# A change to a kernel

A Trainium2 kernel in raw Bass. Each change is traced through the code before it is run; then its result is given, and at the end why.

## The inputs

From the reference program:

~~~python
D_MODEL = 1024
BATCH = 1
SEQ = 512
DEPTH = 2
DEC_BATCH = 8
DEC_SEQ = 16
PAST_LEN = 256
CHUNK = 64
N_A_LAYERS = DEPTH // 2
N_B_LAYERS = DEPTH - N_A_LAYERS
MLSTM_INNER = 2 * D_MODEL
MLSTM_HEADS = 4
MLSTM_HEAD_DIM = MLSTM_INNER // MLSTM_HEADS
QKV_BLOCK = 4
CONV_WIDTH = 4
MLA_HEADS = 8
QK_NOPE_DIM = 128
QK_ROPE_DIM = 64
V_HEAD_DIM = 128
KV_LORA_RANK = 256
Q_LORA_RANK = 384
MLA_GATE_WIDTH = MLA_HEADS * V_HEAD_DIM
MLA_SCALE = 1.0 / math.sqrt(QK_NOPE_DIM + QK_ROPE_DIM)
ROPE_BASE = 10000.0
Q_BLOCK = 128
EPS = 1e-6
kernel_name = "yoco_mlstm_mla_stream_step"
~~~

The reference program's inputs, by name, type and shape:

~~~text
x_prompt: float32 [1, 512, 1024]
x_sample: float32 [8, 16, 1024]
state_mlstm_C: float32 [1, 8, 4, 512, 512]
state_mlstm_n: float32 [1, 8, 4, 512]
state_mlstm_m: float32 [1, 8, 4]
state_mlstm_conv: float32 [1, 8, 3, 2048]
cache_mla_ckv: float32 [8, 256, 256]
cache_mla_kpe: float32 [8, 256, 64]
a_norm_w: float32 [1, 1024]
a_w_in: float32 [1, 1024, 4096]
a_conv_w: float32 [1, 4, 2048]
a_conv_b: float32 [1, 2048]
a_w_q: float32 [1, 512, 4, 4]
a_w_k: float32 [1, 512, 4, 4]
a_w_v: float32 [1, 512, 4, 4]
a_w_gates: float32 [1, 6144, 8]
a_b_gates: float32 [1, 8]
a_outnorm_w: float32 [1, 2048]
a_skip: float32 [1, 2048]
a_w_out: float32 [1, 2048, 1024]
kv_norm_w: float32 [1024]
kv_w_dkv: float32 [1024, 320]
kv_latent_norm_w: float32 [256]
kv_w_uk: float32 [256, 8, 128]
kv_w_uv: float32 [256, 8, 128]
b_norm_w: float32 [1, 1024]
b_w_in: float32 [1, 1024, 1408]
b_q_norm_w: float32 [1, 384]
b_w_uq: float32 [1, 384, 1536]
b_w_out: float32 [1, 1024, 1024]
final_norm_w: float32 [1024]
~~~

## The kernel

This version passes the check below. Parts that the changes do not touch are left out, as marked.

~~~python
import math
from contextlib import ExitStack
import concourse.bass as bass
from concourse import mybir
F32 = mybir.dt.float32
BF16 = mybir.dt.bfloat16
ACT = mybir.ActivationFunctionType
ALU = mybir.AluOpType
AX_X = mybir.AxisListType.X
P = 128
SEQ, STREAMS, STEP, PAST = 512, 8, 16, 256
T = SEQ + STREAMS * STEP
TT = T // P
NP = SEQ // P
HALF = T // 2
D = 1024
KD = D // P
INNER = 2 * D
NI = INNER // P
HEADS, HD = 4, 512
KH = HD // P
TAPS = 4
# ... lines 23 to 27 left out
LAT, ROPE, QLORA = 256, 64, 384
RT, QT = LAT // P, QLORA // P
AH = 8
PAIRS = AH // 2
# ... lines 32 to 34 left out
FAR = -1e30
SLOTS = 4
CS = 4
STEPS = 2 * KH
# ... lines 39 to 63 left out
    def value(self, ahead=0):
# ... lines 65 to 74 left out
    def up(self, sem, step=1):
        self.tally(sem, step).k += 1
        return step
    def skip(self, sem, n=1, step=1):
        self.tally(sem, step).k += n
    def all(self, sem, ahead=0, step=1):
        t = self.tally(sem, step)
        v = t.value(ahead)
        return v if t.j is not None or v > 0 else None
    def next(self, sem, step=1):
        v = self.all(sem, 1, step)
        self.skip(sem, 1, step)
        return v
# ... lines 88 to 101 left out
def program(nc, i, o):
    with ExitStack() as ctx:
# ... lines 104 to 110 left out
        work = [pb("work_a", 1024), pb("work_b", 1024)]
        bank = [pb(f"bank_{n}", 512) for n in range(4)]
# ... lines 113 to 117 left out
        def halves(buf):
            return buf[:, :].rearrange("p (a b) -> p a b", a=2)[:, :, 0:HALF]
        def two(ap):
            return ap.rearrange("p (a b) -> p a b", a=2)
        def sb(name, shape, dt=F32):
            return ctx.enter_context(nc.sbuf_tensor(name, shape, dt))
        ident = sb("ident", [P, P])
# ... lines 125 to 148 left out
        def take(*dims):
            return shaped(cut(math.prod(dims)), dims)
        def take16(*dims):
            return shaped(cut(math.prod(dims) // 2).bitcast(BF16), dims)
        class Buffers:
            def __init__(self, stage, fill, free, bfill, bfree):
                def raised(what, which):
                    return {n: sem(f"{stage}_{what}_{n}") for n in which}
                self.fill, self.free = raised("work_filled", fill), raised("work_emptied", free)
                self.bfill, self.bfree = raised("bank_filled", bfill), raised("bank_emptied", bfree)
        A = Buffers("A", (0, 1), (0, 1), (0, 2), (0, 2))
        G = Buffers("G", (0, 1), (), (0, 2, 3), (0,))
        C = Buffers("C", (0, 1), (0, 1), (), ())
        Dd = Buffers("D", (), (), (0,), ())
        Dd.fill, Dd.free = C.fill, C.free
        E = Buffers("E", (0, 1), (0, 1), range(4), range(4))
        F = Buffers("F", (0, 1), (0, 1), (), ())
        O = Buffers("O", (0, 1), (0, 1), (), ())
        H = Buffers("H", (0, 1), (), (2, 3), (2, 3))
        names = """const_in ones_ready squares root normed tap0 conv_done xcs_ready xc_kept tail_kept
# ... lines 169 to 186 stand in the diff
         pv_mm, norm_done, turn_mm, turn_out, pc_mm, pc_out, y_added) = (sem(n) for n in names)
        x_in = [sem(f"x_in{n}") for n in range(4)]
# ... lines 189 to 258 left out
        bmask = take(STREAMS + 2)
# ... lines 260 to 262 left out
        parity = take(2, P)
        later = take(2, P)
# ... lines 265 to 276 left out
        og = gate
        ckv = take(RT, T)
# ... lines 279 to 295 stand in the diff
        osT = take(RT, AH, STREAMS, STEP)
        q0 = top[0]
        csq = take(QT, T)
        top[0] = q0
        qs = take(3, STREAMS, AH, STEP)
# ... lines 301 to 305 left out
        pairw = take(17, P)
        uq = pairw[:, 0:9].rearrange("p (a b) c -> p a b c", a=3)
        uk = pairw[:, 9:13].rearrange("p (a b) c -> p a b c", a=2)
        ukt = pairw[:, 13:17].rearrange("p (a b) c -> p a b c", a=2)
# ... lines 310 to 318 stand in the diff
        out_sq = [take(SEQ) for _ in range(2)]
        sample_sq = take(KD, P)
# ... lines 321 to 349 left out
            return PROJ * h + (KH if h else PROJ)
        def key_kept(h, j):
# ... lines 352 to 357 stand in the diff
            return xin[s][:, PROMPT_X:XPW].rearrange("p (b w) -> p b w", w=HIST + STEP)[:, :, tap:tap + n]
        @block.sync
        def _(sp):
# ... lines 361 to 367 left out
            sp.dma_start(vec[:], i["vec"]).then_inc(vec_in, c.up(vec_in, 16))
# ... lines 369 to 372 left out
            for dst, name in [(wv_c, "wv"), (wk_c[:], "wk"), (bdmask[:], "bdmask")]:
                sp.dma_start(dst, i[name]).then_inc(base_in, c.up(base_in, 16))
# ... lines 375 to 413 left out
            def stage_b(h):
                for n in range(STEPS):
# ... lines 416 to 428 left out
                    if n == 1:
                        if h:
                            sp.wait_ge(y_ready, 2 * h)
                        sp.dma_start(zh, chunks(z_dram, h, slice(0, T))).then_inc(hz_in, 16)
                    if n == 6:
# ... lines 434 to 437 left out
                        else:
                            sp.dma_start(x1, i["x"]).then_inc(x1_in, c.up(x1_in, 16))
# ... lines 440 to 442 left out
            for dst, src in ((o["s_n"], n_t), (o["p_n"], p_n), (o["m"], m_out[0:HEADS])):
                sp.dma_start(dst, src).then_inc(out_done, c.up(out_done, 16))
            for s in range(CS):
                sp.wait_ge(c_out[s], 16 * HEADS * STEPS // CS)
            for s in range(2):
# ... lines 448 to 454 stand in the diff
                    load_weight((m + 1) * SLOTS + 2 * NI + s, s, C.fill[s // 2] if s % 2 == 0 else None)
            c.rounds(KD // 2, stage_c)
            at = 2 * NI + 2 * KD + SLOTS
            load_weight(at + 0, 0, Dd.fill[0])
            load_weight(at + 1, 1, Dd.fill[1])
            load_weight(at + 2, 2, Dd.fill[0])
            sp.dma_start(pairw, i["pairw"][0]).then_inc(pair_in, c.up(pair_in, 16))
# ... lines 462 to 466 left out
            sp.wait_ge(kpe_ready, c.next(kpe_ready))
            sp.dma_start(o["kpe"], kpe[0:ROPE]).then_inc(out_done, c.up(out_done, 16))
# ... lines 469 to 499 left out
        def _(pe):
            c = Counts(pe)
            mm = nc.tensor.matmul
            def tokens(buf, lhs, rhs, first, last):
                for a in range(2):
                    done = mm(halves(buf)[:, a, :], lhs, rhs[:, a * HALF:(a + 1) * HALF], start=first, stop=last)
                return done
# ... lines 507 to 628 left out
            def scores(h, t):
                if t == 0:
                    pe.wait_ge(q_out, (KH + 1) * (h + 1))
                    pe.wait_ge(k_kept, KH * (h + 1))
                    if h:
                        pe.wait_ge(bc_out, h + 1)
                        pe.wait_ge(small_out, 2 * h)
                if h and t >= 2:
                    pe.wait_ge(score_out, TT * h + t - 1)
                q0 = t * P
                for q in range(KH):
                    last = mm(score_bank(h, t), k_t[:, q, q0:q0 + P], xc[:, h * KH + q, q0:q0 + WID[t]],
                              start=q == 0, stop=q == KH - 1)
                    if q == KH - 1:
                        last.then_inc(score_mm, 1)
                    if t == 0:
                        old_sum(h, q)
                    elif h and t >= 2 and t - 2 + q < NP:
                        key_sum(t - 2, t - 2 + q)
# ... lines 648 to 717 left out
            def turn(h, t, steps):
                pe.wait_ge(norm_done, TT * h + t + 1)
                pe.wait_ge(upd_done, 4 * steps - 3)
                if TT * h + t:
                    pe.wait_ge(turn_out, TT * h + t)
                for q in range(KH):
                    last = nc.tensor.transpose(bank[0][:, q * P:(q + 1) * P], hn[t % 2][:, q * P:(q + 1) * P], ident[:])
                last.then_inc(turn_mm, 1)
# ... lines 726 to 832 left out
            last.then_inc(G.bfill[2], c.up(G.bfill[2]))
# ... lines 834 to 838 left out
            def mean_square(sq_tiles, n):
# ... lines 840 to 844 left out
                last.then_inc(G.bfill[3], c.up(G.bfill[3]))
            project(Dd, 1, weights(1), xk, KD)
            project(Dd, 0, weights(2), xk, KD)
            pe.wait_ge(normed, c.all(normed, ahead=KD))
# ... lines 849 to 857 stand in the diff
            mean_square(csq, QT)
            project(Dd, 1, weights(3), xb, KD)
            pe.wait_ge(root, c.next(root))
            pe.wait_ge(lat_ready, c.next(lat_ready))
            for r in range(RT):
                last = nc.tensor.transpose(bank[0][:, r * P:(r + 1) * P], ckv[:, r, SEQ:T], ident[:])
            last.then_inc(Dd.bfill[0], c.up(Dd.bfill[0]))
            pe.wait_ge(kpe_ready, c.next(kpe_ready))
            pe.wait_ge(cq_ready, c.next(cq_ready))
            pe.wait_ge(Dd.free[0], c.all(Dd.free[0]))
            pe.wait_ge(Dd.free[1], c.all(Dd.free[1]))
# ... lines 869 to 874 stand in the diff
                for r in range(RT):
                    mm(bank[s][:, 0:PAST], qb[s][:, r, :], own[:, 2 * r:2 * r + 2, :], start=r == 0, stop=False)
                mm(bank[s][:, 0:PAST], qb[s][:, 2, :], own[:, 4:6, :], start=False, stop=True)
                for r in range(RT):
                    mm(bank[s][:, PAST:PAST + P], qb[s][:, r, :], ckv[:, r, SEQ:T], start=r == 0, stop=False)
                mm(bank[s][:, PAST:PAST + P], qb[s][:, 2, :], kpe[:, SEQ:T], start=False, stop=False)
                mm(bank[s][:, PAST:PAST + P], ones16[0:1, :], own_keys[0:1, b, :],
                                    start=False, stop=True).then_inc(E.bfill[s], c.up(E.bfill[s]))
# ... lines 883 to 888 left out
            def out_calls(n):
                for _ in range(n):
                    t, k = next(out_order)
                    w = t % 2
                    if k == 0:
                        if t < SLOTS:
                            slot = (2 + t) % SLOTS
                            pe.wait_ge(w_in[slot], c.next(w_in[slot], step=16))
                        else:
                            pe.wait_ge(out_w_in, 16 * (KD - SLOTS))
                        if (due := c.all(O.free[w])) is not None:
                            pe.wait_ge(O.free[w], due)
                        else:
                            pe.wait_ge(E.free[1], c.all(E.free[1]))
                            pe.wait_ge(gate_out, c.all(gate_out))
                    if t == 0 and k == KD - 1:
                        pe.wait_ge(E.free[0], c.all(E.free[0]))
                    last = mm(work[1][:, w * SEQ:(w + 1) * SEQ], out_weight(t, k), og[:, k, 0:SEQ],
                              start=k == 0, stop=k == KD - 1)
                    if k == KD - 1:
                        last.then_inc(O.fill[w], c.up(O.fill[w]))
                        c.skip(O.free[w])
            def stage_e(p):
                pe.wait_ge(pair_in, c.next(pair_in, step=16))
                project(E, 0, lambda k: uq[:, 0, k, :], cq, QT)
                if p:
                    pe.wait_ge(gate_out, c.all(gate_out))
                project(E, 1, lambda k: uq[:, 1, k, :], cq, QT)
                project(E, 0, lambda k: uq[:, 2, k, :], cq, QT)
                for a in range(2):
                    w = 1 - a
                    pe.wait_ge(E.free[w], c.all(E.free[w]))
                    for r in range(RT):
                        last = mm(work[w][:, 0:SEQ], uk[:, a, r, :], ckv[:, r, 0:SEQ], start=r == 0, stop=r == RT - 1)
# ... lines 923 to 929 stand in the diff
                    for r in range(RT):
                        last = mm(work[0][:, t * 2 * P:(t + 1) * 2 * P], ckv[:, r, t * P:(t + 1) * P],
# ... lines 932 to 975 stand in the diff
                def gate_tiles(k_all):
                    for at in k_all:
                        r, k = divmod(at, KD)
                        slot = (2 * p + r) % SLOTS
                        if k == 0:
                            pe.wait_ge(w_in[slot], c.next(w_in[slot], step=16))
                            if r == 0:
                                pe.wait_ge(E.free[1], c.all(E.free[1]))
                            else:
                                pe.wait_ge(gate_out, c.all(gate_out))
                        last = tokens(work[1], ring[:, slot, k, :], xb[:, k, :], k == 0, k == KD - 1)
# ... lines 987 to 1011 stand in the diff
                s = b % 2
                pe.wait_ge(prob_ready, c.next(prob_ready))
                pe.wait_ge(E.bfree[2 + s], c.all(E.bfree[2 + s]))
                for q in range(3):
                    last = nc.tensor.transpose(bank[2 + s][:, q * P:(q + 1) * P], pexp_f[s][:, q * P:(q + 1) * P], ident[:])
                last.then_inc(E.bfill[2 + s], c.up(E.bfill[2 + s]))
                c.skip(E.bfree[2 + s])
            def sample_outputs(b):
                s = b % 2
                pe.wait_ge(E.bfree[2 + s], c.all(E.bfree[2 + s]))
                if (due := c.all(F.free[s])) is not None:
                    pe.wait_ge(F.free[s], due)
# ... lines 1024 to 1073 left out
        def _(act):
# ... lines 1075 to 1165 left out
            def weights(h):
# ... lines 1167 to 1171 left out
                for t in range(NP - 1):
                    a_s = cols[:, 0, t, h:h + 1]
                    raised = exp_ready if t == NP - 2 else act_own
# ... lines 1175 to 1193 left out
            def turned(h, t):
                act.wait_ge(turn_mm, TT * h + t + 1)
                if h and t in (0, NP):
                    act.wait_ge(y_ready, 2 * h - 1 if t == 0 else 2 * h)
                for q in range(KH):
                    raised = turn_out if q == KH - 1 else act_own
                    on = V_ON + h * KH + q
                    op = nc.scalar.activation(h_t[:, q, t * P:(t + 1) * P], bank[0][:, q * P:(q + 1) * P], ACT.Copy,
                                              scale=vec[:, on:on + 1])
                    op.then_inc(raised, c.up(raised))
# ... lines 1204 to 1276 left out
            act.wait_ge(Dd.bfill[0], c.next(Dd.bfill[0]))
            nc.scalar.activation(kv_tok, bank[0][:, 0:LAT], ACT.Copy).then_inc(tok_ready, c.up(tok_ready))
            def exponentials(bufs, b, out, n):
                act.wait_ge(max_ready, c.next(max_ready))
                op = nc.scalar.activation(out, bank[b][:, 0:n], ACT.Exp, bias=nmx[:, b:b + 1], scale=ASCALE,
# ... lines 1282 to 1288 stand in the diff
                    act.wait_ge(gate_out, c.all(gate_out))
                    for a in range(2):
                        tile = gate[:, 2 * p + a, :]
                        nc.scalar.activation(tile, tile, ACT.Silu).then_inc(gate_ready, c.up(gate_ready))
                def keep_gate(r):
                    if p == PAIRS - 1:
                        return
                    act.wait_ge(gate_mm, c.next(gate_mm))
                    op = nc.scalar.activation(two(gate[:, 2 * p + 2 + r, :]), halves(work[1]), ACT.Copy)
                    op.then_inc(gate_out, c.up(gate_out))
                act.wait_ge(E.fill[0], c.next(E.fill[0]))
# ... lines 1300 to 1326 stand in the diff
                s = b % 2
                if (due := c.all(F.fill[s])) is not None:
                    act.wait_ge(F.fill[s], due)
                act.wait_ge(E.bfill[2 + s], c.next(E.bfill[2 + s]))
                op = nc.scalar.activation(pts[s].rearrange("p a b -> p (a b)"), bank[2 + s][:, 0:3 * P], ACT.Copy)
                op.then_inc(E.bfree[2 + s], c.up(E.bfree[2 + s]))
                c.skip(F.fill[s])
            def square_out(t):
# ... lines 1335 to 1337 left out
                dst = out_sq[t % 2] if t else out_sum
                nc.scalar.activation(dst, x1[:, t, 0:SEQ], ACT.Square).then_inc(out_squared, c.up(out_squared))
# ... lines 1340 to 1366 left out
        def _(dve):
# ... lines 1368 to 1380 left out
            def add_square(k):
                dve.wait_ge(squares, c.next(squares))
                raised = squares_summed if k == KD - 1 else dve_own
# ... lines 1384 to 1415 left out
            def stage_a(j):
                for s in range(2):
# ... lines 1418 to 1433 left out
                    for tap in range(1, TAPS):
# ... lines 1435 to 1438 left out
                        raised = conv_done if tap == TAPS - 1 else dve_own
# ... lines 1440 to 1571 left out
            def weight_args(h):
                if h:
                    dve.wait_ge(pv_mm, TT * h - 1)
                for t in range(TT):
                    raised = dmax_ready if t == TT - 1 else dve_own
# ... lines 1577 to 1633 left out
            def add_skip(h, part, tile):
                dve.wait_ge(turn_out, TT * h + tile + 1)
                for q in range(KH):
                    n = h * KH + q
                    raised = y_added if q == KH - 1 else dve_own
# ... lines 1639 to 1683 left out
            def stage_c(m):
                for s in range(2):
# ... lines 1686 to 1688 left out
                    v.tensor_tensor(x, x, halves(work[s]), ALU.add).then_inc(C.free[s], c.up(C.free[s]))
# ... lines 1690 to 1694 left out
            for n, dst in enumerate((ckv[:, 0, :], ckv[:, 1, :], pe_raw)):
                w = n % 2
                dve.wait_ge(Dd.fill[w], c.next(Dd.fill[w]))
                op = v.tensor_tensor(two(dst), halves(work[w]), two(rstd[:]), ALU.mult)
                op.then_inc(Dd.free[w], c.up(Dd.free[w]))
                for k in range(4 * n, min(4 * n + 4, KD)):
                    scale_norm(xb, x1, V_BN, rstd[:], k, normed)
# ... lines 1702 to 1729 stand in the diff
                op.then_inc(max_ready, c.up(max_ready))
            def probabilities(bufs, b, rows):
                dve.wait_ge(bufs.bfree[b], c.next(bufs.bfree[b]))
# ... lines 1733 to 1762 stand in the diff
                    raised = (pair_done, dve_own, dve_own, E.free[1])[n]
                    op = v.tensor_copy(qs[:, r, :, p * 2 + a, :], own_tiles(work[1][:, n * P:(n + 1) * P]))
                    op.then_inc(raised, c.up(raised))
                def outputs(a):
                    if p == 0:
                        dve.wait_ge(Dd.free[a], KD // 2 + 4)
                    else:
                        dve.wait_ge(gate_ready, c.next(gate_ready))
                    dve.wait_ge(E.fill[0], c.next(E.fill[0]))
# ... lines 1772 to 1788 stand in the diff
            def add_out(t):
                w = t % 2
                dve.wait_ge(O.fill[w], c.next(O.fill[w]))
                x = x1[:, t, 0:SEQ]
                op = v.tensor_tensor(x, x, work[1][:, w * SEQ:(w + 1) * SEQ], ALU.add)
# ... lines 1794 to 1841 left out
        def _(pool):
# ... lines 1843 to 1849 left out
            for n in range(NI):
                for q, w in enumerate((wv_c, wk_s[:, 0:NI])):
                    op = g.tensor_tensor(basis[:, q, n, 0:P].rearrange("p (a b) -> p a b", b=4), bdmask[:],
                                         w[:, n].unsqueeze(1).to_broadcast([P, 32, 4]), ALU.mult)
                    raised = basis_ready if q else pool_own
# ... lines 1855 to 1877 left out
            def head_basis(h):
                if h:
                    pool.wait_ge(proj_mm, PROJ * h)
                for n, (out, w) in enumerate(((bdk, wk_s), (bdq, wq_c))):
                    for q in range(KH):
                        raised = bd_ready if n == 1 and q == KH - 1 else pool_own
# ... lines 1884 to 1895 left out
            def add_k(h, t):
                if t == 1:
                    pool.wait_ge(kw_ready, 6 * (h + 1))
                    first = kh[:, :, 0, :]
                else:
                    pool.wait_ge(pool_own, c.all(pool_own))
                    first = kwsum
                raised = kwsum_ready if t == NP - 1 else pool_own
# ... lines 1904 to 1929 left out
            c.skip(squares_summed)
            for k in range(1, KD):
                pool.wait_ge(squares, c.next(squares))
                raised = squares_summed if k == KD - 1 else pool_own
# ... lines 1934 to 1945 stand in the diff
                op = g.tensor_tensor(out_sum, out_sum, out_sq[t % 2], ALU.add)
                op.then_inc(out_summed, c.up(out_summed))
# ... lines 1948 to 1950 left out
def _lay_out(np, x):
    f = np.float32
    at = lambda name: np.asarray(x[name])
    tokens = np.concatenate([at("x_prompt").reshape(SEQ, D), at("x_sample").reshape(STREAMS * STEP, D)])
# ... lines 1955 to 1980 left out
    rows = np.concatenate([bg.T, np.zeros((HEADS, 1), f), at("state_mlstm_m")[0].T, keep, reset,
                           np.eye(HEADS, dtype=f)], axis=1)
    token = np.arange(P)
    stream_of = token // STEP
    after = token[:, None] > token[None, :]
    other = stream_of[:, None] != stream_of[None, :]
    later = np.stack([after, after | other], axis=1).astype(f) * f(-FAR)
    parity = np.broadcast_to((stream_of % 2)[None, None, :] == np.arange(2)[None, :, None], (P, 2, P)).astype(f)
    bmask = np.concatenate([stream_of[:, None] == np.arange(STREAMS)[None, :],
                            (stream_of % 2)[:, None] == np.arange(2)[None, :]], axis=1).astype(f)
    c0 = at("state_mlstm_C")[0].transpose(1, 0, 3, 2).reshape(HEADS, 4, 2, KH, P, HD)
    c0 = c0.transpose(0, 2, 3, 4, 1, 5).reshape(HEADS * STEPS, P, 4, HD)
    n0 = at("state_mlstm_n")[0].reshape(STREAMS, HEADS, KH, P).transpose(3, 1, 2, 0)
    half = ROPE // 2
    pos = np.concatenate([np.arange(SEQ), PAST + np.tile(np.arange(STEP), STREAMS)]).astype(f)
    inv = f(10000.0) ** (-np.arange(half, dtype=f) / f(half))
# ... lines 1997 to 2011 stand in the diff
    kpe_t = np.concatenate([kpe_c, kpe_c], axis=2).transpose(0, 2, 1).reshape(STREAMS, P, 2, P)
# ... lines 2013 to 2023 stand in the diff
_OUT = {"y": (P, KD, T), "ckv": (P, RT, T), "kpe": (ROPE, T), "conv": (P, NI, 1 + STREAMS, HIST),
        "s_c": (HEADS * STEPS, P, 4, HD), "p_c": (HEADS * KH, P, HD), "s_n": (P, HEADS, KH, STREAMS),
        "p_n": (P, HEADS, KH), "m": (HEADS, 1 + STREAMS)}
def kernel(**inputs):
# ... lines 2028 to 2037 left out
    y, ckv, kpe, conv, s_c, p_c, s_n, p_n, m = (np.asarray(r[f"out_{n}"]) for n in
# ... lines 2039 to 2041 left out
    kpe = kpe.T
# ... lines 2043 to 2053 left out
~~~

## The check

Each version is built for the chip and then run in the instruction-level simulator with its race detector on. The run must end, and the outputs must be finite and agree with the reference within bounds. A version can fail by a data race, a semaphore race, a deadlock, NaN or inf, wrong values, a read of memory that it has not written, or a refusal by the build. The simulator fills memory that was never written with NaN and refuses most reads of bytes that still belong to an earlier tile.

## Change 1, to the kernel above

~~~diff
--- before.py
+++ after.py
@@ -169,18 +169,18 @@
             vs_ready ks_ready zs_ready stage_left softplus exp_args exp_rows sel_ready cols_ready misc_in
             hk_in hv_in hz_in bd_ready qm_ready kw_ready kwsum_ready
             dmax_ready var_ready pow_ready y_ready out_done pair_in lat_ready kpe_ready
-            qz_ready pair_done max_ready
+            qpe_ready pair_done max_ready kpe_swapped
             prob_ready qb_ready tok_ready y_out dve_own act_own pool_own
-            x1_in basis_ready rope_mm vec_in base_in squares_summed gates_ready cq_ready masks_ready gate_mm gate_out gate_ready
+            x1_in basis_ready raw_kept vec_in base_in squares_summed gates_ready cq_ready masks_ready gate_mm gate_out gate_ready
             out_squared out_summed prompt_root sample_squared sample_root y_sample
             bc_mm bc_out proj_mm q_out k_kept exp_ready score_mm score_out small_mm small_out upd_mm upd_done pv_mm norm_done turn_mm turn_out pc_mm pc_out y_added""".split()
         (const_in, ones_ready, squares, root, normed, tap0, conv_done, xcs_ready, xc_kept, tail_kept,
          vs_ready, ks_ready, zs_ready, stage_left, softplus, exp_args, exp_rows, sel_ready, cols_ready, misc_in,
          hk_in, hv_in, hz_in, bd_ready, qm_ready, kw_ready, kwsum_ready,
          dmax_ready, var_ready, pow_ready, y_ready, out_done, pair_in, lat_ready, kpe_ready,
-         qz_ready, pair_done, max_ready,
+         qpe_ready, pair_done, max_ready, kpe_swapped,
          prob_ready, qb_ready, tok_ready, y_out, dve_own, act_own, pool_own,
-         x1_in, basis_ready, rope_mm, vec_in, base_in, squares_summed, gates_ready,
+         x1_in, basis_ready, raw_kept, vec_in, base_in, squares_summed, gates_ready,
          cq_ready, masks_ready, gate_mm, gate_out, gate_ready,
          out_squared, out_summed, prompt_root, sample_squared, sample_root, y_sample,
          bc_mm, bc_out, proj_mm, q_out, k_kept, exp_ready, score_mm, score_out, small_mm, small_out, upd_mm, upd_done,
@@ -279,17 +279,16 @@
         kpe = take(T)
         cq = take(QT, T)
         rope_c, rope_s = take(T), take(T)
-        swap = take(P)
         uv = take(RT, AH * P)
         pe_raw = take(T)
         rot = take(T)
         lsq = take(QT, T)
         kv_tok = take(LAT)
         lrstd, qrstd = take(T), take(T)
-        mask_l, mask_r = take16(P), take16(P)
         ones16 = take16(P)
         own_keys = take16(STREAMS, P)
-        mask_rows = take(2 * P + STREAMS * P)
+        mask_rows = take(STREAMS * P)
+        pexp = [take(SEQ) for _ in range(2)]
         k0 = top[0]
         xk = take(KD, T)
         top[0] = k0
@@ -310,9 +309,8 @@
         qn = [take(T) for _ in range(2)]
         kn = [take(SEQ) for _ in range(2)]
         vp = take(NP, 2 * P)
-        ptm = take(NP, SEQ)
-        qz = take(2, T)
-        pexp = [take(SEQ) for _ in range(2)]
+        ptm = [take(NP, SEQ) for _ in range(2)]
+        qpe = take(T)
         top[0] = 0
         out_w = take(KD - SLOTS, KD, P)
         out_sum = take(SEQ)
@@ -352,6 +350,8 @@
             before = sum(vector_keeps(h, n) == vector_keeps(h, j) for n in range(j + 1))
             return KH * h + before if vector_keeps(h, j) else (KH + 1) * h + before + (1 if h else 0)
         out_after = {0: (0, 1), 1: (2,), 3: (3,), 4: (4,), 5: (5,)}
+        def swapped(n):
+            return slice(32 * (n ^ 1), 32 * (n ^ 1) + 32)
         def own_tiles(ap):
             return ap.rearrange("p (b t) -> p b t", t=STEP)
         def x_streams(s, tap, n=STEP):
@@ -448,7 +448,7 @@
                 sp.wait_ge(cp_out[s], 16 * HEADS * KH // 2)
             sp.wait_ge(out_done, c.all(out_done, step=16))
             sp.wait_ge(y_ready, 2 * HEADS)
-            for dst, name in ((rope_c, "cos"), (rope_s, "sin"), (swap, "swap"), (uv, "uv"), (mask_rows[0:1], "masks")):
+            for dst, name in ((rope_c, "cos"), (rope_s, "sin"), (uv, "uv"), (mask_rows[0:1], "masks")):
                 sp.dma_start(dst, i[name]).then_inc(misc_in, c.up(misc_in, 16))
             def stage_c(m):
                 for s in range(SLOTS):
@@ -849,9 +849,6 @@
             project(Dd, 1, weights(3), xb, KD)
             mean_square(lsq, RT)
             project(Dd, 0, weights(0), xb, KD)
-            for a in range(2):
-                last = mm(bank[2 + a][:, 0:HALF], swap, pe_raw[:, a * HALF:(a + 1) * HALF], start=True, stop=True)
-            last.then_inc(rope_mm, c.up(rope_mm))
             project(Dd, 1, weights(1), xb, KD)
             project(Dd, 0, weights(2), xb, KD)
             pe.wait_ge(root, c.next(root))
@@ -869,6 +866,8 @@
             def sample_scores(b):
                 s = b % 2
                 own = keys[b % 3]
+                if b == 0:
+                    pe.wait_ge(masks_ready, c.next(masks_ready))
                 pe.wait_ge(keys_in[b % 3], c.next(keys_in[b % 3], step=16))
                 pe.wait_ge(qb_ready, c.next(qb_ready))
                 pe.wait_ge(E.bfree[s], c.all(E.bfree[s]))
@@ -923,7 +922,11 @@
                     last.then_inc(E.fill[w], c.up(E.fill[w]))
                     c.skip(E.free[w])
                 pe.wait_ge(E.free[1], c.all(E.free[1]))
-                tokens(work[1], swap, pe_raw, True, True).then_inc(E.fill[1], c.up(E.fill[1]))
+                for a in range(2):
+                    for r in range(RT):
+                        at = (2 * a + r) * P
+                        last = mm(work[1][:, at:at + P], ukt[:, a, r, :], qn[a][:, SEQ:T], start=True, stop=True)
+                last.then_inc(E.fill[1], c.up(E.fill[1]))
                 c.skip(E.free[1])
                 pe.wait_ge(E.free[0], c.all(E.free[0]))
                 for t in range(NP):
@@ -932,44 +935,38 @@
                                   uv[:, r, bass.ts(p, 2 * P)], start=r == 0, stop=r == RT - 1)
                 last.then_inc(E.fill[0], c.up(E.fill[0]))
                 c.skip(E.free[0])
-                pe.wait_ge(E.free[1], c.all(E.free[1]))
-                for a in range(2):
-                    for r in range(RT):
-                        at = (2 * a + r) * P
-                        last = mm(work[1][:, at:at + P], ukt[:, a, r, :], qn[a][:, SEQ:T], start=True, stop=True)
-                last.then_inc(E.fill[1], c.up(E.fill[1]))
-                c.skip(E.free[1])
-                def scores(u):
-                    a, t = divmod(u, NP)
+                def scores(t):
                     n = (t + 1) * P
-                    b = u % 2
-                    if u == 0:
-                        pe.wait_ge(qz_ready, c.next(qz_ready))
+                    if t == 0:
+                        pe.wait_ge(qpe_ready, c.next(qpe_ready))
                         if p == 0:
                             pe.wait_ge(tok_ready, c.next(tok_ready))
-                            pe.wait_ge(masks_ready, c.next(masks_ready))
-                    if (due := c.all(E.bfree[b])) is not None:
-                        pe.wait_ge(E.bfree[b], due)
-                    mm(bank[b][:, 0:n], qn[a][:, t * P:(t + 1) * P], kn[a][:, 0:n], start=True, stop=False)
-                    mm(bank[b][:, n - P:n], mask_l[0:1, :], mask_r[0:1, :], start=False, stop=False)
-                    op = mm(bank[b][:, 0:n], qz[:, a, t * P:(t + 1) * P], kpe[:, 0:n], start=False, stop=True)
-                    op.then_inc(E.bfill[b], c.up(E.bfill[b]))
-                    c.skip(E.bfree[b])
-                def turn(u):
-                    t, b = u % NP, 2 + u % 2
-                    pe.wait_ge(prob_ready, c.next(prob_ready))
-                    if (due := c.all(E.bfree[b])) is not None:
-                        pe.wait_ge(E.bfree[b], due)
-                    for s in range(t + 1):
-                        last = nc.tensor.transpose(bank[b][:, s * P:(s + 1) * P], pexp[u % 2][:, s * P:(s + 1) * P], ident[:])
-                    last.then_inc(E.bfill[b], c.up(E.bfill[b]))
-                    c.skip(E.bfree[b])
+                    for a in range(2):
+                        if (due := c.all(E.bfree[a])) is not None:
+                            pe.wait_ge(E.bfree[a], due)
+                        mm(bank[a][:, 0:n], qn[a][:, t * P:(t + 1) * P], kn[a][:, 0:n], start=True, stop=False)
+                    for a in range(2):
+                        rows = slice(a * ROPE, (a + 1) * ROPE)
+                        op = mm(bank[a][:, 0:n], qpe[rows, t * P:(t + 1) * P], kpe[rows, 0:n], start=False, stop=True,
+                                tile_position=(a * ROPE, 0))
+                        op.then_inc(E.bfill[a], c.up(E.bfill[a]))
+                        c.skip(E.bfree[a])
+                def turn(t):
+                    for a in range(2):
+                        b = 2 + a
+                        pe.wait_ge(prob_ready, c.next(prob_ready))
+                        if (due := c.all(E.bfree[b])) is not None:
+                            pe.wait_ge(E.bfree[b], due)
+                        for s in range(t + 1):
+                            last = nc.tensor.transpose(bank[b][:, s * P:(s + 1) * P], pexp[a][:, s * P:(s + 1) * P], ident[:])
+                        last.then_inc(E.bfill[b], c.up(E.bfill[b]))
+                        c.skip(E.bfree[b])
                 def outputs(a):
-                    pe.wait_ge(E.bfree[2], c.all(E.bfree[2]))
-                    pe.wait_ge(E.bfree[3], c.all(E.bfree[3]))
-                    pe.wait_ge(E.free[0], c.all(E.free[0]))
+                    pe.wait_ge(E.bfree[2 + a], c.all(E.bfree[2 + a]))
+                    if a == 0:
+                        pe.wait_ge(E.free[0], c.all(E.free[0]))
                     for s in range(NP):
-                        last = mm(work[0][:, a * SEQ + s * P:a * SEQ + SEQ], vp[:, s, a * P:(a + 1) * P], ptm[:, s, s * P:SEQ],
+                        last = mm(work[0][:, a * SEQ + s * P:a * SEQ + SEQ], vp[:, s, a * P:(a + 1) * P], ptm[a][:, s, s * P:SEQ],
                                   start=s == 0, stop=True, skip_group_check=True)
                     last.then_inc(E.fill[0], c.up(E.fill[0]))
                     c.skip(E.free[0])
@@ -987,25 +984,30 @@
                         if k == KD - 1:
                             last.then_inc(gate_mm, c.up(gate_mm))
                             c.skip(gate_out)
-                def filler(n, part):
+                gates = iter(range(2 * KD))
+                def filler(n_gate, n_out):
                     if p < PAIRS - 1:
-                        gate_tiles([2 * n + part])
+                        gate_tiles([next(gates) for _ in range(n_gate)])
                     else:
-                        out_calls({0: (1, 1), 1: (1, 0)}[part][n % 2])
+                        out_calls(n_out)
                 scores(0)
-                for u in range(1, 2 * NP):
-                    scores(u)
-                    filler(u - 1, 0)
-                    filler(u - 1, 1)
-                    if u == NP + 1:
-                        outputs(0)
-                    turn(u - 1)
-                turn(2 * NP - 1)
+                filler(4, 3)
+                scores(1)
+                turn(0)
+                filler(4, 3)
+                scores(2)
+                turn(1)
+                filler(2, 2)
+                scores(3)
+                turn(2)
+                filler(4, 4)
+                turn(3)
                 if p == PAIRS - 1:
                     sample_scores(0)
-                filler(2 * NP - 1, 0)
+                filler(1, 0)
+                outputs(0)
                 outputs(1)
-                filler(2 * NP - 1, 1)
+                filler(1, 0)
             for p in range(PAIRS):
                 stage_e(p)
             def sample_turn(b):
@@ -1282,7 +1284,14 @@
                                           accum_out=rsum[:, b:b + 1])
                 op.then_inc(bufs.bfree[b], c.up(bufs.bfree[b]))
             def stage_e(p):
-                for w, dst in ((0, qn[0]), (1, qn[1]), (0, pe_raw)):
+                act.wait_ge(E.fill[0], c.next(E.fill[0]))
+                for n in range(4):
+                    if n == 3:
+                        act.wait_ge(raw_kept, c.next(raw_kept))
+                    raised = E.free[0] if n == 3 else act_own
+                    op = nc.scalar.activation(two(rot[swapped(n)]), halves(work[0])[32 * n:32 * n + 32], ACT.Copy)
+                    op.then_inc(raised, c.up(raised))
+                for w, dst in ((1, qn[0]), (0, qn[1])):
                     act.wait_ge(E.fill[w], c.next(E.fill[w]))
                     nc.scalar.activation(two(dst), halves(work[w]), ACT.Copy).then_inc(E.free[w], c.up(E.free[w]))
                 if p:
@@ -1300,27 +1309,29 @@
                 act.wait_ge(E.fill[0], c.next(E.fill[0]))
                 op = nc.scalar.activation(vp.rearrange("p a b -> p (a b)"), work[0][:, :], ACT.Copy)
                 op.then_inc(E.free[0], c.up(E.free[0]))
-                def turned(u):
-                    t, b = u % NP, 2 + u % 2
-                    act.wait_ge(E.bfill[b], c.next(E.bfill[b]))
-                    op = nc.scalar.activation(ptm[:, 0:t + 1, t * P:(t + 1) * P],
-                                              bank[b][:, 0:(t + 1) * P].rearrange("p (a b) -> p a b", b=P), ACT.Copy)
-                    op.then_inc(E.bfree[b], c.up(E.bfree[b]))
-                for u in range(2 * NP):
-                    exponentials(E, u % 2, pexp[u % 2][:, 0:(u % NP + 1) * P], (u % NP + 1) * P)
-                    if u:
-                        turned(u - 1)
-                    if u == NP:
+                def turned(t):
+                    for a in range(2):
+                        b = 2 + a
+                        act.wait_ge(E.bfill[b], c.next(E.bfill[b]))
+                        op = nc.scalar.activation(ptm[a][:, 0:t + 1, t * P:(t + 1) * P],
+                                                  bank[b][:, 0:(t + 1) * P].rearrange("p (a b) -> p a b", b=P), ACT.Copy)
+                        op.then_inc(E.bfree[b], c.up(E.bfree[b]))
+                for t in range(NP):
+                    if t:
+                        turned(t - 1)
+                    if t == 2:
                         keep_gate(0)
-                    if p == PAIRS - 1 and u in (NP, NP + 1):
-                        sample_queries(u - NP)
-                turned(2 * NP - 1)
+                    for a in range(2):
+                        exponentials(E, a, pexp[a][:, 0:(t + 1) * P], (t + 1) * P)
+                    if p == PAIRS - 1 and t >= 2:
+                        sample_queries(t - 2)
+                turned(NP - 1)
                 keep_gate(1)
                 c.skip(E.fill[0], 2)
-                c.skip(E.fill[1], 3)
+                c.skip(E.fill[1], 2)
             def sample_queries(b):
                 if b == 0:
-                    act.wait_ge(E.free[1], 4 * PAIRS)
+                    act.wait_ge(E.free[1], 3 * PAIRS)
                 op = nc.scalar.activation(qb[b % 2], qs[:, :, b].rearrange("p a h t -> p a (h t)"), ACT.Copy)
                 op.then_inc(qb_ready, c.up(qb_ready))
             def sample_turned(b):
@@ -1702,28 +1713,25 @@
             invert(lrstd)
             for k in range(RT):
                 scale_norm(ckv, ckv, V_LN, lrstd, k, lat_ready if k == RT - 1 else dve_own)
-            dve.wait_ge(misc_in, 16 * 11)
-            def rotate(outs, done, free):
-                v.tensor_tensor(two(rot), halves(work[1]), two(rope_s), ALU.mult).then_inc(dve_own, c.up(dve_own))
-                v.tensor_tensor(pe_raw, pe_raw, rope_c, ALU.mult).then_inc(free, c.up(free))
+            dve.wait_ge(misc_in, 16 * 10)
+            def rotate(out, done):
+                v.tensor_tensor(rot, rot, rope_s, ALU.mult).then_inc(dve_own, c.up(dve_own))
                 dve.wait_ge(dve_own, c.all(dve_own))
-                dve.wait_ge(free, c.all(free))
-                for m, (rows, out) in enumerate(outs):
-                    raised = done if m == len(outs) - 1 else dve_own
-                    v.tensor_tensor(out[rows], pe_raw[rows], rot[rows], ALU.add).then_inc(raised, c.up(raised))
-            dve.wait_ge(rope_mm, c.next(rope_mm))
-            for a in range(2):
-                part = slice(a * HALF, (a + 1) * HALF)
-                op = v.tensor_tensor(rot[:, part], bank[2 + a][:, 0:HALF], rope_s[:, part], ALU.mult)
-                op.then_inc(dve_own, c.up(dve_own))
-            v.tensor_tensor(pe_raw, pe_raw, rope_c, ALU.mult).then_inc(dve_own, c.up(dve_own))
+                v.tensor_tensor(out, pe_raw, rot, ALU.add).then_inc(done, c.up(done))
+            v.tensor_tensor(kpe, pe_raw, rope_c, ALU.mult).then_inc(dve_own, c.up(dve_own))
+            dve.wait_ge(kpe_swapped, 1)
+            v.tensor_tensor(rot, rot, rope_s, ALU.mult).then_inc(dve_own, c.up(dve_own))
             dve.wait_ge(dve_own, c.all(dve_own))
-            v.tensor_tensor(kpe, pe_raw, rot, ALU.add).then_inc(kpe_ready, c.up(kpe_ready))
+            v.tensor_tensor(kpe, kpe, rot, ALU.add).then_inc(kpe_ready, c.up(kpe_ready))
             invert(qrstd)
             for k in range(QT):
                 scale_norm(cq, cq, V_QN, qrstd, k, cq_ready if k == QT - 1 else dve_own)
-            def row_max(bufs, b, n):
+            def row_max(bufs, b, n, hide=False):
                 dve.wait_ge(bufs.bfill[b], c.next(bufs.bfill[b]))
+                if hide:
+                    unseen = bank[b][0:ROPE, n - ROPE:n]
+                    v.tensor_scalar(unseen, unseen, FAR, None, ALU.add).then_inc(dve_own, c.up(dve_own))
+                    dve.wait_ge(dve_own, c.all(dve_own))
                 v.reduce_max(mx[:, b:b + 1], bank[b][:, 0:n], AX_X).then_inc(dve_own, c.up(dve_own))
                 dve.wait_ge(dve_own, c.all(dve_own))
                 op = v.tensor_scalar(nmx[:, b:b + 1], mx[:, b:b + 1], -ASCALE, None, ALU.mult)
@@ -1733,30 +1741,24 @@
                 v.reciprocal(rinv[:, b:b + 1], rsum[:, b:b + 1]).then_inc(dve_own, c.up(dve_own))
                 dve.wait_ge(dve_own, c.all(dve_own))
                 v.tensor_scalar(rows, rows, rinv[:, b:b + 1], None, ALU.mult).then_inc(prob_ready, c.up(prob_ready))
-            v.memset(qz, 0.0).then_inc(dve_own, c.up(dve_own))
-            dve.wait_ge(dve_own, c.all(dve_own))
             def stage_e(p):
+                dve.wait_ge(E.fill[0], c.next(E.fill[0]))
+                op = v.tensor_tensor(two(pe_raw), halves(work[0]), two(rope_c), ALU.mult)
+                op.then_inc(raw_kept, c.up(raw_kept))
+                dve.wait_ge(E.free[0], 6 * p + 1)
+                rotate(qpe, qpe_ready)
+                dve.wait_ge(qpe_ready, c.all(qpe_ready))
+                if p == 0:
+                    dve.wait_ge(masks_ready, c.next(masks_ready))
+                for a, rows in enumerate((slice(0, ROPE), slice(ROPE, P))):
+                    op = v.tensor_copy(qs[rows, 2, :, p * 2 + a, :], own_tiles(qpe[rows, SEQ:T]))
+                    op.then_inc(dve_own, c.up(dve_own))
+                c.skip(E.fill[0])
                 c.skip(E.fill[1])
-                c.skip(E.free[1])
                 for a in range(2):
                     w = 1 - a
-                    if a:
-                        c.skip(E.fill[0], 2)
                     dve.wait_ge(E.fill[w], c.next(E.fill[w]))
                     v.tensor_copy(kn[a], work[w][:, 0:SEQ]).then_inc(E.free[w], c.up(E.free[w]))
-                dve.wait_ge(E.fill[1], c.next(E.fill[1]))
-                v.tensor_tensor(pe_raw, pe_raw, rope_c, ALU.mult).then_inc(dve_own, c.up(dve_own))
-                v.tensor_tensor(two(rot), halves(work[1]), two(rope_s), ALU.mult).then_inc(E.free[1], c.up(E.free[1]))
-                dve.wait_ge(dve_own, c.all(dve_own))
-                dve.wait_ge(E.free[1], c.all(E.free[1]))
-                for a, rows in enumerate((slice(0, ROPE), slice(ROPE, P))):
-                    raised = qz_ready if a else dve_own
-                    v.tensor_tensor(qz[rows, a, :], pe_raw[rows], rot[rows], ALU.add).then_inc(raised, c.up(raised))
-                dve.wait_ge(qz_ready, c.all(qz_ready))
-                dve.wait_ge(dve_own, c.all(dve_own))
-                for a in range(2):
-                    op = v.tensor_copy(qs[:, 2, :, p * 2 + a, :], own_tiles(qz[:, a, SEQ:T]))
-                    op.then_inc(dve_own, c.up(dve_own))
                 dve.wait_ge(E.fill[1], c.next(E.fill[1]))
                 for n in range(4):
                     a, r = divmod(n, RT)
@@ -1772,17 +1774,16 @@
                     h = p * 2 + a
                     op = v.tensor_tensor(og[:, h, 0:SEQ], work[0][:, a * SEQ:(a + 1) * SEQ], gate[:, h, 0:SEQ], ALU.mult)
                     op.then_inc(E.free[0], c.up(E.free[0]))
-                for u in range(2 * NP):
-                    row_max(E, u % 2, (u % NP + 1) * P)
-                    if u == 0:
-                        c.skip(E.fill[0])
-                    else:
-                        probabilities(E, (u - 1) % 2, pexp[(u - 1) % 2][:, 0:((u - 1) % NP + 1) * P])
-                    if u == NP + 1:
-                        outputs(0)
-                probabilities(E, 1, pexp[1])
+                c.skip(E.fill[0])
+                for t in range(NP):
+                    n = (t + 1) * P
+                    for a in range(2):
+                        row_max(E, a, n, hide=True)
+                    for a in range(2):
+                        probabilities(E, a, pexp[a][:, 0:n])
                 if p == PAIRS - 1:
                     row_max(E, 0, 3 * P)
+                outputs(0)
                 outputs(1)
             for p in range(PAIRS):
                 stage_e(p)
@@ -1934,12 +1935,16 @@
                 g.tensor_tensor(gate[:, 0, :], gate[:, 0, :], gate[:, k, :], ALU.add).then_inc(raised, c.up(raised))
                 if k < KD - 1:
                     pool.wait_ge(pool_own, c.all(pool_own))
-            pool.wait_ge(misc_in, 16 * 11)
-            for dst, first in ((mask_l, 0), (mask_r, P)):
-                g.tensor_copy(dst[0:1], mask_rows[0:1, first:first + P]).then_inc(pool_own, c.up(pool_own))
-            op = g.tensor_copy(own_keys[0:1].rearrange("p a b -> p (a b)"), mask_rows[0:1, 2 * P:])
+            pool.wait_ge(misc_in, 16 * 10)
+            op = g.tensor_copy(own_keys[0:1].rearrange("p a b -> p (a b)"), mask_rows[0:1])
             op.then_inc(pool_own, c.up(pool_own))
-            g.memset(ones16[0:1], 1.0).then_inc(masks_ready, c.up(masks_ready))
+            g.memset(ones16[0:1], 1.0).then_inc(pool_own, c.up(pool_own))
+            pool.wait_ge(Dd.free[0], KD // 2 + 2)
+            for n in range(4):
+                raised = kpe_swapped if n == 3 else pool_own
+                g.tensor_copy(rot[swapped(n)], pe_raw[32 * n:32 * n + 32]).then_inc(raised, c.up(raised))
+            pool.wait_ge(kpe_ready, c.next(kpe_ready))
+            g.memset(qs[:, 2], 0.0).then_inc(masks_ready, c.up(masks_ready))
             pool.wait_ge(out_squared, c.next(out_squared))
             for t in range(1, KD):
                 pool.wait_ge(out_squared, c.next(out_squared))
@@ -1997,15 +2002,13 @@
     ang = (pos[None, :] * inv[:, None]).astype(f)
     cos = np.tile(np.cos(ang), (4, 1)).astype(f)
     sin = np.tile(np.concatenate([-np.sin(ang), np.sin(ang)]), (2, 1)).astype(f)
-    swap = np.zeros((P, P), f)
-    swap[(token // ROPE) * ROPE + (token + half) % ROPE, token] = 1.0
     uq = at("b_w_uq")[0].reshape(QT, P, PAIRS, 2, P + ROPE)
     nope = uq[..., :P].transpose(2, 1, 3, 0, 4)
     rope = uq[..., P:].transpose(2, 1, 0, 3, 4).reshape(PAIRS, P, 1, QT, P)
     uk = at("kv_w_uk")
     uk_a = uk.reshape(RT, P, PAIRS, 2, P).transpose(2, 1, 3, 0, 4)
     uk_t = uk.transpose(2, 1, 0).reshape(P, PAIRS, 2, RT, P).transpose(1, 0, 2, 3, 4)
-    pairw = np.concatenate([np.concatenate([nope, rope], axis=2).reshape(PAIRS, P, 9, P),
+    pairw = np.concatenate([np.concatenate([rope, nope], axis=2).reshape(PAIRS, P, 9, P),
                             uk_a.reshape(PAIRS, P, 4, P), uk_t.reshape(PAIRS, P, 4, P)], axis=2)
     ckv_c, kpe_c = at("cache_mla_ckv"), at("cache_mla_kpe")
     keys_t = ckv_c.transpose(0, 2, 1).reshape(STREAMS, RT, P, 2, P).transpose(0, 2, 1, 3, 4).reshape(STREAMS, P, 4, P)
@@ -2013,11 +2016,11 @@
     by_token = ckv_c.reshape(STREAMS, 2, P, RT, P).transpose(0, 2, 1, 3, 4).reshape(STREAMS, P, 4, P)
     keys = np.concatenate([keys_t, kpe_t, by_token], axis=2)
     own_keys = np.where(stream_of[None, :] == np.arange(STREAMS)[:, None], 0.0, FAR)
-    masks = np.concatenate([token < 64, np.where(token < 64, 0.0, FAR), own_keys.reshape(-1)]).astype(f)[None]
+    masks = own_keys.reshape(1, -1).astype(f)
     return {
         "x": _tiles(tokens.T, KD), "stream": stream, "vec": vec, "wq": padded(compact("a_w_q")), "wq_rep": wq_rep,
         "wk": padded(compact("a_w_k")), "wv": compact("a_w_v"), "gqkv": gqkv, "hist": hist, "rows": rows,
-        "later": later, "parity": parity, "bmask": bmask, "c0": c0, "n0": n0, "cos": cos, "sin": sin, "swap": swap,
+        "later": later, "parity": parity, "bmask": bmask, "c0": c0, "n0": n0, "cos": cos, "sin": sin,
         "uv": _tiles(at("kv_w_uv").reshape(LAT, AH * P), RT), "pairw": pairw, "keys": keys, "masks": masks, "ident": np.eye(P, dtype=f),
         "bdmask": (np.arange(32)[None, :, None] == (token // 4)[:, None, None]).astype(f) * np.ones((1, 1, 4), f),
     }
~~~

### Trace

1. Hunks, in order.
- Names: `qz_ready` becomes `qpe_ready`, `rope_mm` becomes `raw_kept`, and `kpe_swapped` is new.
- Arena: `swap`, `mask_l` and `mask_r` go, `mask_rows` shrinks, `pexp` moves before `k0`, `ptm` doubles, `qz` becomes `qpe`.
- `swapped(n)` is new; SP loads four misc items instead of five.
- PE: the swap matmuls go, `masks_ready` moves to `sample_scores(0)`, the `ukt` products come earlier, scores and turns take both heads per tile, fillers are recounted.
- ACT: `rot` is filled from `work[0]`; `turned` covers two heads.
- DVE: `rotate`, `kpe`, `row_max(hide)`, `qs` and the order of `outputs`.
- Pool: swap copies for kpe and a memset of `qs[:, 2]`.
- Host: `pairw` order, no `swap`, `masks` holds only own keys.

2. Names and loads. The string and the tuple both have `qpe_ready pair_done max_ready kpe_swapped`, and `raw_kept` stands in the old place of `rope_mm` in both. Old misc loads were 11 with five here, so six are elsewhere. Now 6 + 4 = 10, which is what DVE and Pool wait for. `masks` is (1, 1024) and `mask_rows` is 8*128 = 1024. Closed.

3. Space. Before `k0`: minus 128 (swap), 128 (two take16) and 256, plus 1024, a net of +512 floats. In the later hunk: +2048 - 640 - 1024 = +384. Growth is 2048 and 1536 bytes per partition. The total depends on omitted lines, so no sum is formed.

4. Is `uq` in step with the host? `[rope, nope]` puts rope at `uq[:, 0]`, nope of head 0 at 1 and head 1 at 2. PE sends them to work 0, 1, 0. ACT reads `rot` from work 0, then `(1, qn[0])`, `(0, qn[1])`. They match.

5. Counts of `E.fill` and `E.free`. Per pair `E.fill[0]` rises for rope, nope 1, kn 1, vp and outputs twice: 6. ACT takes 1 and 2, then 3 and 4 by its two waits before `vp`, and skips 2. DVE takes 1, skips 2, takes 3 (kn, w=0), skips 4, takes 5 and 6. `E.fill[1]` rises 3 times: ACT takes 1 and skips 2; DVE skips 1, takes 2 and 3. `E.free[0]` rises by rot, qn[1], kn[1], vp and outputs twice: 6, so `6 * p + 1` (1, 7, 13, 19) is the rot copy. No other increment can give it, since PE's next use of work 0 waits for it. `E.free[1]` rises 3 times per pair, so `3 * PAIRS` = 12 is right.

6. The rotation. `swapped` gives 0→32, 1→0, 2→96, 3→64, the same map as the old matrix. `pe_raw` is raised on `raw_kept`, not `dve_own`; does DVE read it back safely in `rotate`? ACT's n == 3 waits for `raw_kept` before it raises `E.free[0]`, for which DVE waits. Closed. Overwriting `rot` for pair p+1 needs DVE's read at p finished: PE waited `qpe_ready` in `scores(0)` before the next projection. At p = 0 PE has waited `kpe_ready`.

7. Who reads `work[0]` meanwhile? DVE reads `halves(work[0])` after `E.fill[0]`, and ACT's copies n = 0, 1, 2 wait only for the same fill. Both engines read the same banks and quadrants with no order between them; only n == 3 is ordered. The Trainium skill's PSUM page says such read against read collides on silicon. In the check the question is whether the detector counts two reads. Neither changes bytes, and a read pair is no data race in the usual sense; the printed lines do not settle the bank rule. It stays an open risk.

8. kpe. Pool waits `Dd.free[0]` at 4 + 2 = 6: four rounds of stage C, then n = 0 and n = 2 (`pe_raw`). So `pe_raw` is complete. Pool writes `rot`, DVE waits `kpe_swapped` 1, and the next writer of `pe_raw` is DVE after that wait. Pool's cores run ahead of each other, but the last copy's completion needs every core, each having served its earlier shares in order. The copies shift partitions by 32 on Pool; the Trainium skill does not say whether such a shift is refused.

9. The memset of `qs[:, 2]`. `osT` takes 2048 floats at `k0`, `qs` starts there, so plane 2 is 4096 to 5120: inside `xk` (5120), outside `csq` (2048 to 3968). PE's last `xk` read is `weights(2)`, whose fill precedes `pe_raw`, then `kpe_ready`, for which Pool waits. DVE waits `masks_ready` before the first row copies. Even heads then hold rows 0:64 and odd ones 64:128, zeros elsewhere, as `qz` did. `ones16` and `own_keys` precede `masks_ready`, which PE awaits in `sample_scores(0)`.

10. Mask. Formerly rows below 64 got FAR on the last 64 columns. Now `bank[b][0:ROPE, n - ROPE:n]` gets FAR in place, at n = 128, 256, 384 and 512. `dve_own` is awaited before `reduce_max`, and ACT exponentiates after `max_ready`. The values stay finite and exp gives 0.

11. Row tiles. Both full-height products precede the 64-row ones. Those start at partitions 0 and 64, matching tile positions (0,0) and (64,0), and write bank 0 and bank 1, so row tiles never share a bank. `kpe` has both halves duplicated.

12. Tile loop. t = 0: `row_max` for a = 0, 1, two exponentials, two `prob_ready`. PE: `scores(1)` needs `bfree` 1 on each bank, which ACT raises; `turn(0)` takes `prob_ready` 1, 2. At t = 1 ACT does `turned(0)` before writing `pexp`, so the transposes that read it are over. t = 2: `turned(1)`, `keep_gate(0)`, exponentials. PE has issued `turn(1)` before its third filler waits `gate_out`. t = 3: `scores(3)` needs exponentials of t = 2, free once `keep_gate(0)` passed; its eight gate tiles came in fillers 4 + 4. No cycle.

13. Filler totals are 4+4+2+4+1+1 = 16 = 2*KD, and 3+3+2+4 = 12 out calls against 8 + 4 before. The order in `out_order` is left out; the total before the stage ends is equal.

14. Outputs. `outputs(0)` waits `E.bfree[2]` and `E.free[0]` at 4; `outputs(1)` waits `E.bfree[3]` only, yet writes columns 512 and up of `work[0]`, another bank than DVE reads. `ptm[a]` is rewritten only after a later PE turn. In the last pair DVE runs the sample `row_max` before `outputs(0)`, and PE likewise issues `sample_scores(0)` first; `qb_ready` comes from ACT at t = 2, behind `E.free[1]` 12, already reached.

15. `ukt` products read `qn[0]` (after `E.free[1]`) and `qn[1]` (after `E.free[0]`, waited for kn 1). Closed.

16. Weighing. Counts, values and waits agree. The riskiest new access is the unordered pair of reads in step 7; `act.wait_ge(raw_kept, ...)` at n == 3 closes only the release of the buffer, not the overlap. If two reads of a bank count as a conflict, B comes first in pair 0. Otherwise nothing printed fails; the unformed space sum and Pool's shifted copies are smaller risks. The forecast is a pass, with B as the alternative.

Verdict before the run: it passes the check (chance of passing: 66 in 100).

### Result

The version failed with a data race.

~~~text
PsumBankConflict: PSUM bank conflict (core 0): Activation READ(work_a) and the earlier DVE READ(work_a) both use PSUM bank 0, partitions 0-31, and nothing orders them: the earlier instruction is DVE instruction #784 and engine Activation is only synchronized with DVE instructions through #783.
Prior Instruction I-5099 : DVE TensorTensor wait:S[E_work_filled_0]>=1 out=[dt.float32@arena_set+22528:[[36976, 128], [1, 640]]] in=[dt.float32@work_a_set:[[1024, 128], [512, 2], [1, 320]], dt.float32@arena_set+19200:[[36976, 128], [1, 640]]] op=AluOpType.mult  update:S[raw_kept]++1
Current Instruction I-3672 : ACT Activation wait:S[E_work_filled_0]>=1 out=[dt.float32@arena_set+1206400:[[36976, 32], [1, 640]]] in=[dt.float32@work_a_set:[[1024, 32], [512, 2], [1, 320]], 0, 1, 0] func=ActivationFunctionType.Copy  update:S[act_own]++1
~~~

## Trying a fix

Step 7 found this fault: the DVE multiply that raises `raw_kept` and ACT's copy for n = 0 both read `work_a`, bank 0, partitions 0-31, after `E_work_filled_0` >= 1. ACT has to wait for `raw_kept` before its first copy, not only at n == 3.

~~~diff
--- before.py
+++ after.py
@@ -1286,7 +1286,6 @@
             def stage_e(p):
                 act.wait_ge(E.fill[0], c.next(E.fill[0]))
+                act.wait_ge(raw_kept, c.next(raw_kept))
                 for n in range(4):
-                    if n == 3:
-                        act.wait_ge(raw_kept, c.next(raw_kept))
                     raised = E.free[0] if n == 3 else act_own
                     op = nc.scalar.activation(two(rot[swapped(n)]), halves(work[0])[32 * n:32 * n + 32], ACT.Copy)
~~~

All four ACT copies now follow the DVE read, and the count of `raw_kept` is still one per pair. DVE raises it without needing anything from these copies, so no cycle arises. What may have been hidden is PE's read of `og` head 6: `outputs(1)` no longer waits for DVE's `outputs(0)`, and `out_calls` waits only at k == 7; the order of the calls is left out. That weighs more than the arena space. Chance of passing: 72 in 100.

The patched version failed with a data race.

~~~text
RaceCondition: Single-core race (core 0)
READ(arena) without proper synchronization with prior op WRITE(arena) which is DVE instruction #996, but this READ is only synchronized with DVE instructions through #993.
Prior Instruction I-5515 : DVE TensorTensor wait:S[E_work_filled_0]>=23 out=[dt.float32@arena_set+14080:[[36976, 128], [1, 512]]] in=[dt.float32@work_a_set:[[1024, 128], [1, 512]], dt.float32@arena_set+14080:[[36976, 128], [1, 512]]] op=AluOpType.mult  update:S[E_work_emptied_0]++1
Current Instruction I-2789 :  PE Matmult out=[dt.float32@work_b_set:[[1024, 128], [1, 512]]] in=[dt.float32@arena_set+14080:[[36976, 128], [1, 512]], dt.float32@ring_set+2816:[[4096, 128], [1, 128]]] start_tensor_calc=False stop_tensor_calc=False tile_size=(128, 128) tile_position=(0, 0) 
~~~

### A second try, on top of the first

The first fault is gone; another that it hid now shows. DVE #996, waiting for `E_work_filled_0` >= 23 = 6 * 3 + 5, is pair 3's `outputs(0)`: it writes `og` head 6. PE reads that range with ring offset 2816 = 2 * 1024 + 6 * 128, slot 2, so t = 0, k = 6 of `out_calls`; it knows DVE only through #993. Formerly `outputs(1)` awaited every `E.free[0]` so far, head 6 included. Change 1 put that wait under `if a == 0:`, leaving only the wait at `k == KD - 1`, one call late. A repair must order head 6 before k = 6. Moving the wait in `out_calls` to `KD - 2` does this, covers k = 7 as well, and leaves `outputs(1)` free of the wait on head 0.

~~~diff
--- before.py
+++ after.py
@@ -901,5 +901,5 @@
                             pe.wait_ge(E.free[1], c.all(E.free[1]))
                             pe.wait_ge(gate_out, c.all(gate_out))
-                    if t == 0 and k == KD - 1:
+                    if t == 0 and k == KD - 2:
                         pe.wait_ge(E.free[0], c.all(E.free[0]))
                     last = mm(work[1][:, w * SEQ:(w + 1) * SEQ], out_weight(t, k), og[:, k, 0:SEQ],
~~~

Both `outputs` calls precede this read in PE's order, so the wait asks for 24, after heads 6 and 7 are written. DVE needs `sample_scores(0)` and PE's two `outputs` calls, issued before, to reach them, so no deadlock is expected. The left-out order of calls likely takes t = 0 first, as the old wait already assumed. The remaining risk is a further hidden fault in the sample phase or its arena, against counts that the trace closed. Chance of passing: 80 in 100.

The patched version passed the check.

Both races are gone from the check; the version was not run on a chip. The patch cures both: ACT's four copies follow DVE's read, giving up their overlap, and k = 6 follows head 6. That wait also asks for head 7, more than k = 6 needs. "free of the wait on head 0" should name a = 0, which is head 6 in pair 3. "The left-out order of calls likely takes t = 0 first" guesses at left-out lines, and "Both `outputs` calls precede this read" rests on the same order. The clean run bears both out: a wait placed before `outputs(0)` would ask for 22 at most, and a read of head 6 for another t ahead of the wait would still race.

## Why change 1 failed

Two engines may not use one PSUM bank and quadrant at once, reads against reads included. The message and the Trainium skill's PSUM page agree on this. A wait at n == 3 orders nothing for n = 0, 1 and 2, and `halves` spans columns 0-319 and 512-831, so bank 1 was exposed too. Before the change ACT alone read this projection, through `(0, pe_raw)`.

The second rule is plain: a reader on another engine needs a wait that covers the write. Program order on PE puts the read of `og` after `outputs(1)`, but says nothing of DVE's progress. The wait that `outputs(1)` made for its own PSUM buffer had also published head 6 to the output projection. Once it stood under `if a == 0:`, it asked for 22 in pair 3, while head 6 is written by the 23rd increment.

A chip would be harmed if the PSUM reads overlap: the page measured ScalarE against VectorE reads raising `PSUM_COLLISION` on 20 of 20 executes, mostly with wrong data. This kernel was not run on one.

The trace in hindsight. Step 7 found the exact pair and then left it an open risk: "a read pair is no data race in the usual sense; the printed lines do not settle the bank rule." Step 7 itself had cited the page's read-against-read rule, so the unordered conflict was established before the run, and only whether the detector enforces the rule was left to the message. Its "Neither changes bytes" is also misleading, since the page reports colliding readers receiving wrong data.

The error is in step 16: it called the pair a risk and ranked a pass above it. Its "Counts, values and waits agree" and "Otherwise nothing printed fails" are false as well: the counts agree, but a wait was missing for the second race too.

Step 14 saw that `outputs(1)` no longer waits for `E.free[0]`, but tested only the bank and `ptm[a]`. It did not ask who reads `og` next. Step 13 compared the totals of the output calls and left their order open; 12 calls before `outputs(0)` do not order the calls that follow.

Step 8 left Pool's partition shift open, and step 3 the space sum. The patched version builds and passes with the same shifted copies and the same arena, so the check accepts both.

To carry over. When a change lets a second engine use a PSUM buffer, require that every two accesses by different engines to one bank and quadrant be ordered, by one wait or a chain of waits, even though neither writes. A wait placed ahead of only the last of several partition slices leaves the earlier ones exposed. When a change removes a wait, list every later read or write that leaned on it, not only those of the buffer that it named.
